# A change to a kernel

A Trainium2 kernel in Tile. Each change is traced through the code before it is run; then its result is given, and at the end why.

## The inputs

From the reference program:

~~~python
D_MODEL = 1024
BATCH = 1
SEQ = 1024
DEPTH = 1
DEC_BATCH = 1
DEC_SEQ = 64
PAST_LEN = 512
CHUNK = 64
N_HEADS_A = 16
N_KV_A = 4
HEAD_DIM_A = 64
GROUP_A = N_HEADS_A // N_KV_A
WINDOW = 128
WINDOW_CHUNKS = WINDOW // CHUNK
BAND = (WINDOW_CHUNKS + 1) * CHUNK
ROT_DIM = HEAD_DIM_A // 4
ROPE_THETA = 500000.0
WIDTH_A = N_HEADS_A * HEAD_DIM_A
KV_WIDTH_A = N_KV_A * HEAD_DIM_A
N_HEADS_B = 8
HEAD_DK_B = 128
HEAD_DV_B = 128
CONV_W = 4
QK_WIDTH_B = N_HEADS_B * HEAD_DK_B
WIDTH_B = N_HEADS_B * HEAD_DV_B
CONV_CH = 2 * QK_WIDTH_B + WIDTH_B
SPLITS = (WIDTH_A, KV_WIDTH_A, KV_WIDTH_A, WIDTH_A, CONV_CH, N_HEADS_B, N_HEADS_B, WIDTH_B, D_MODEL, D_MODEL)
D_IN = sum(SPLITS)
ALPHA = (2.0 * DEPTH) ** 0.25
BETA_INIT = (8.0 * DEPTH) ** -0.25
LN_EPS = 1e-5
RMS_EPS = 1e-6
L2_EPS = 1e-6
NEG_INF = -1e30
kernel_name = "hybrid_swa_sink_gated_deltanet_stream_step"
_first_inputs = setup_inputs
_narrow_inputs = setup_inputs
~~~

The reference program's inputs, by name, type and shape:

~~~text
x_prompt: float32 [1, 1024, 1024]
x_sample: float32 [1, 64, 1024]
cache_attn_k: float32 [1, 128, 4, 64]
cache_attn_v: float32 [1, 128, 4, 64]
state_conv: float32 [1, 3, 3072]
state_delta: float32 [1, 8, 128, 128]
w_in: float32 [1024, 8720]
attn_sinks: float32 [16]
conv_w: float32 [4, 3072]
a_log: float32 [8]
dt_bias: float32 [8]
delta_norm_w: float32 [128]
w_o_attn: float32 [1024, 1024]
w_o_delta: float32 [1024, 1024]
w_out: float32 [1024, 1024]
ln_g: float32 [1024]
ln_b: float32 [1024]
~~~

## The kernel

This version passes the check below. Parts that the changes do not touch are left out, as marked.

~~~python
import itertools
from contextlib import ExitStack, contextmanager
import numpy as np
import concourse.bacc as bacc
import concourse.bass as bass
import concourse.tile as tile
from concourse import mybir
from concourse.bass_utils import run_bass_kernel_spmd
F32 = mybir.dt.float32
F32R = mybir.dt.float32r
I32 = mybir.dt.int32
U8 = mybir.dt.uint8
AF = mybir.ActivationFunctionType
ALU = mybir.AluOpType
AX = mybir.AxisListType
PSUM = bass.MemoryType.PSUM
DRAM = bass.MemoryType.DRAM
D = 1024
SEQ = 1024
DEC = 64
NT = SEQ + DEC
KT = 8
PAST = 512
CH = 64
NCH = SEQ // CH + 1
NPAIR = 4
ALPHA = 2.0 ** 0.25
LN_EPS = 1e-5
RMS_EPS = 1e-6
L2_EPS = 1e-6
GROUPS = ((0, 384), (384, 384), (768, 320))
PBW = 6 * NT
EARLY, LATE = (0, 1, 2, 3, 4, 5, 6, 7), (2, 3, 4, 5, 6, 7, 0, 1)
KW = SEQ + 128 + DEC
NTILE_W = 2 + 8 + 8 + 8 + 8 + 32 + 16
SWAPMASK = [i + 8 if i < 8 else i - 8 if i < 16 else i for i in range(32)]
HS = (slice(0, 64), slice(64, 128))
SHORT = 2200
BLOCKS = 60000
NORM = 8000
STEP = (1800, 1600, 2200)
PROD = 4000
CGROUPS = ((0, 4), (4, 4), (8, 4), (12, 4), (16, 1))
class Build:
    def __init__(self, nc, tc, I, O):
        self.nc, self.tc, self.I, self.O = nc, tc, I, O
        self.n = 0
        self.order = EARLY
        self.hp = 0
        self.wn = 0
    def nm(self, s):
        self.n += 1
        return f"{s}_{self.n}"
    @contextmanager
    def urgent(self):
        tc = self.tc
        p = tc.cur_priority
        tc.cur_priority = self.hp
        yield
        self.hp = tc.cur_priority
        tc.cur_priority = p
    def t(self, pool, shape, tag, dt=F32, bufs=None):
        kw = {} if bufs is None else {"bufs": bufs}
        return pool.tile(shape, dt, tag=tag, name=self.nm(tag), **kw)
    def ps(self, shape=(128, 512)):
        return self.bgp.tile([128, 512], F32, tag="bg", name=self.nm("bg"), bufs=5)
    def pjt(self):
        return self.pjp.tile([128, 512], F32, tag="pj", name=self.nm("pj"), bufs=3)
    def split(self, hi, lo, raw):
        self.nc.scalar.activation(hi, raw, AF.Copy)
        self.nc.vector.tensor_tensor(lo, raw, hi.bitcast(F32), ALU.subtract)
    def rsqrt(self, out, a, tag, w):
        nc = self.nc
        ti = self.t(self.tiny, [128, w], tag + "i", I32)
        tf = self.t(self.tiny, [128, w], tag + "f")
        m = out.shape[0]
        ti, tf = ti[:m], tf[:m]
        nc.vector.tensor_scalar(ti, a.bitcast(I32), 1, None, ALU.logical_shift_right)
        nc.vector.tensor_scalar(out.bitcast(I32), ti, -1.0, float(0x5F3759DF), ALU.mult, ALU.add)
        for _ in range(3):
            nc.vector.tensor_tensor(tf, out, out, ALU.mult)
            nc.vector.scalar_tensor_tensor(tf, tf, -0.5, a, ALU.mult, ALU.mult)
            nc.vector.scalar_tensor_tensor(out, tf, 1.5, out, ALU.add, ALU.mult)
    def mm(self, o, l, r, start=True, stop=True):
        self.tc.keep_in_program_order(self.nc.tensor.matmul(o, l, r, start=start, stop=stop))
    def tr(self, o, x):
        self.tc.keep_in_program_order(self.nc.tensor.transpose(o, x, self.ident))
    def weave(self, chain, fill, scale=1.0):
        tc = self.tc
        need = 0
        base = tc.cur_priority
        lead, rest = base, base + 400_000
        for want in chain:
            lead = tc.cur_priority
            tc.cur_priority = rest
            need += want * scale
            while need > 0:
                n = next(fill, None)
# ... lines 99 to 106 left out
    def drain(work):
        for _ in work:
            pass
    def weights(self, parts=1):
        nc = self.nc
        with self.urgent():
            raw = self.t(self.wp, [128, KT, 128], "wraw", bufs=2)
            hi = self.t(self.wp, [128, KT, 128], "whi", F32R, bufs=2)
            lo = self.t(self.wp, [128, KT, 128], "wlo", F32R, bufs=2)
            for i in range(parts):
                k = slice(i * KT // parts, (i + 1) * KT // parts)
                nc.sync.dma_start(raw[:, k], self.I["w_tiles"][self.wn][:, k])
                self.split(hi[:, k], lo[:, k], raw[:, k])
            self.wn += 1
        return hi, lo
    def mm3(self, ps, hi, lo, kt, a, n, first, last):
        xk = self.ring[kt]
        self.mm(ps, hi[:, kt, :], xk[:, 0, a : a + n], first, False)
        yield n
        self.mm(ps, hi[:, kt, :], xk[:, 1, a : a + n], False, False)
        yield n
        self.mm(ps, lo[:, kt, :], xk[:, 0, a : a + n], False, last)
        yield n
    def project(self, evac, edge=False, w=None):
        hi, lo = w or self.weights()
        pss = [None] * 3
        if edge:
            for g, (a, n) in enumerate(GROUPS):
                pss[g] = self.pjt()
            for i, kt in enumerate(self.order):
                for g, (a, n) in enumerate(GROUPS):
                    yield from self.mm3(pss[g][:, :n], hi, lo, kt, a, n, i == 0, i == KT - 1)
            with self.urgent():
                for g, (a, n) in enumerate(GROUPS):
                    evac(g, a, n, pss[g][:, :n])
        else:
            for g, (a, n) in enumerate(GROUPS):
                ps = self.pjt()
                for kt in range(KT):
                    yield from self.mm3(ps[:, :n], hi, lo, kt, a, n, kt == 0, kt == KT - 1)
                evac(g, a, n, ps[:, :n])
    def load_x(self):
        nc = self.nc
        raw = self.t(self.pl, [128, KT, NT], "pl")
        self.ring = [self.t(self.rp, [128, 2, NT], "ring", F32R) for _ in range(KT)]
        self.w0 = []
        for g, (a, n) in enumerate(GROUPS):
            if g < 2:
                self.w0.append(self.weights(4 if g == 0 else 2))
            step = 1 if g == 0 else 2
            with self.urgent():
                for i, k in enumerate(range(0, KT, step)):
                    q = nc.scalar if i % 2 == 0 else nc.sync
                    q.dma_start(raw[:, k : k + step, a : a + n], self.I["xT"][k : k + step, :, a : a + n].rearrange("k p n -> p k n"))
                for kt in range(KT):
                    xk = self.ring[kt]
                    self.split(xk[:, 0, a : a + n], xk[:, 1, a : a + n], raw[:, kt, a : a + n])
    def fetch(self, src, raw, order=range(KT)):
        for kt in order:
            self.nc.sync.dma_start(raw[kt], src[kt])
    def refill(self, raw, src, order):
        self.order = order
        self.fetch(src, raw, [k for k in order if k < len(raw)])
        w = self.weights()
        raw = list(raw)
        while len(raw) < KT:
            raw.append(self.t(self.wp, [128, NT], "wraw", bufs=2))
            with self.urgent():
                self.fetch(src, raw, (len(raw) - 1,))
        self.reload(raw)
        return w
    def reload(self, raw):
        new = []
        for kt in self.order:
            with self.urgent():
                xk = self.t(self.rp, [128, 2, NT], "ring", F32R)
                self.split(xk[:, 0, :], xk[:, 1, :], raw[kt])
            new.append(xk)
        self.ring = [new[self.order.index(kt)] for kt in range(KT)]
    def consts(self):
        nc, I = self.nc, self.I
        cf = self.t(self.cp, [128, 2 * 128 + 2 * 64], "cf")
        nc.scalar.dma_start(cf, I["cf"])
        c = lambda i: cf[:, i * 128 : (i + 1) * 128]
        self.ident, self.stru2 = c(0), c(1)
        c = lambda i: cf[:, 256 + i * 64 : 256 + (i + 1) * 64]
        self.cmask, self.id64 = (c(i) for i in range(2))
# ... lines 194 to 197 left out
        sm = self.t(self.cp, [128, 24 * 4 + 24 * 3 + 4 + 4 + 1 + 8 + 12], "sm")
# ... lines 199 to 204 left out
        self.nsink = self.t(self.cp, [128, 4, 2], "nsink")
# ... lines 206 to 208 left out
        nc, I = self.nc, self.I
        wt = self.t(self.pl, [128, 2, KT, 272], "pl", F32R)
        hi, lo = wt[:, 0], wt[:, 1]
# ... lines 212 to 220 left out
        self.V = self.t(self.ap, [128, 9, 256], "V")
# ... lines 222 to 235 left out
    def gates(self, abt, cg):
# ... lines 237 to 248 left out
        W = [128, 4, NCH]
# ... lines 250 to 253 left out
        nc.scalar.activation(ex, aa, AF.Exp, scale=-1.0)
        nc.scalar.activation(aa, ex, AF.Ln, bias=1.0)
# ... lines 256 to 268 left out
        ps = self.ps()
# ... lines 270 to 278 left out
    def rope(self, ps, a, n, dst):
        nc = self.nc
        raw, sh = (self.t(self.rq, [128, 384], s, bufs=2) for s in ("rraw", "rsh"))
        nc.scalar.activation(raw[:, :n], ps, AF.Copy)
        nc.vector.stream_shuffle(sh[:, :n], raw[:, :n], SWAPMASK)
        nc.vector.tensor_tensor(sh[:, :n], sh[:, :n], self.sinT[:, a : a + n], ALU.mult)
        nc.vector.tensor_tensor(raw[:, :n], raw[:, :n], self.cosT[:, a : a + n], ALU.mult)
        for o, s, w in dst:
            r, t = raw[:, s : s + w], sh[:, s : s + w]
            if len(o.shape) == 3:
                r, t = (v.rearrange("p (c i) -> p c i", i=CH) for v in (r, t))
            nc.vector.tensor_tensor(o, r, t, ALU.add)
    def branch_a_keys(self):
        nc, I = self.nc, self.I
        self.kT = self.t(self.ap, [128, 2, KW], "kT")
        nc.scalar.dma_start(self.kT[:, :, SEQ : SEQ + 128], I["cache_k"])
        self.cv = self.t(self.ap, [128, 256], "cv")
        nc.scalar.dma_start(self.cv, I["cache_v"])
        self.rqp = rq = self.tc.tile_pool(name="rq", bufs=1)
# ... lines 298 to 301 left out
        for g, (a, n) in enumerate(GROUPS):
            for gp in range(2):
                ps = self.ps()[:, :n]
                for kt in range(KT):
                    self.drain(self.mm3(ps, *self.w0[gp], kt, a, n, kt == 0, kt == KT - 1))
                if g < 2:
                    dst = [(self.kT[:, gp, a : a + n], 0, n)]
                else:
                    w = SEQ - a
                    dst = [(self.kT[:, gp, a:SEQ], 0, w), (self.kT[:, gp, SEQ + 128 : KW], w, n - w)]
                self.rope(ps, a, n, dst)
    def branch_a_project(self, gates):
        nc = self.nc
        self.q = self.t(self.pl, [128, 4, NCH, 2, CH], "pl")
        for t in range(8):
            def ev(g, a, n, ps):
                self.rope(ps, a, n, [(self.q[:, t // 2, a // CH : (a + n) // CH, t % 2, :], 0, n)])
            work = self.project(ev)
            if t == 0:
                self.weave(gates, work)
# ... lines 322 to 324 left out
        for t in range(8):
            def ev(g, a, n, ps):
                th = self.t(self.mp, [128, 384], "gt", bufs=3)
                nc.scalar.activation(th[:, :n], ps, AF.Tanh, scale=0.5)
                nc.vector.scalar_tensor_tensor(self.sz[:, t, a : a + n], th[:, :n], 1.0, ps, ALU.add, ALU.mult)
            self.drain(self.project(ev))
        nc.sync.dma_start(self.O["o_nkp"], self.kT[:, :, SEQ - 128 : SEQ])
        nc.sync.dma_start(self.O["o_nks"], self.kT[:, :, KW - 128 : KW])
        nc.sync.dma_start(self.O["o_nvp"], self.V[:, 7, :])
        nc.sync.dma_start(self.O["o_nvs"][0:64], self.cv[64:128, :])
        nc.sync.dma_start(self.O["o_nvs"][64:128], self.V[0:64, 8, :])
    def gate_project(self, dst):
        nc = self.nc
        for t in range(8):
            def ev(g, a, n, ps):
                th = self.t(self.mp, [128, 384], "gt", bufs=3)
                nc.scalar.activation(th[:, :n], ps, AF.Tanh, scale=0.5)
                nc.sync.dma_start(dst[t, :, a : a + n], th[:, :n])
            yield from self.project(ev)
    def scores(self, cp, gp, hf):
        nc = self.nc
        g = 2 * gp + hf
        h0 = 64 * hf
        if cp == 8:
            spans = [(0, SEQ, 0, SEQ, 192)]
        elif cp == 0:
            spans = [(0, 0, 128, 0, 64), (1, 64, 64, 0, 128)]
        else:
            c = 2 * cp
            spans = [(0, c * 64, 0, (c - 2) * 64, 192), (1, c * 64 + 64, 0, (c - 1) * 64, 192)]
        nb = len(spans)
        mx, nm, es, sm = (self.t(self.at, [128, 2, 2], s, bufs=2) for s in ("mx", "nm", "es", "smm"))
        sc = []
        for u in range(2):
            ps = self.ps()
            for b, qc, off, k0, nk in spans:
                self.mm(
                    ps[:, b * 192 + off : b * 192 + off + nk],
                    self.q[h0 : h0 + 64, 2 * gp + u, qc // CH].rearrange("p i q -> p (i q)"),
                    self.kT[h0 : h0 + 64, gp, k0 : k0 + nk],
                )
            if cp == 0:
                for b, qc, off, k0, nk in spans:
                    nc.vector.tensor_reduce(mx[:, u, b : b + 1], ps[:, b * 192 + off : b * 192 + off + nk], AX.X, ALU.max)
            else:
                nc.vector.tensor_reduce(mx[:, u, :nb], ps[:, : 192 * nb].rearrange("p (b k) -> p b k", k=192), AX.X, ALU.max)
            sc.append(ps)
        ns = self.nsink[:, g, :, None].to_broadcast([128, 2, nb])
        nc.vector.scalar_tensor_tensor(nm[:, :, :nb], mx[:, :, :nb], -0.125, ns, ALU.mult, ALU.min)
        nc.vector.tensor_tensor(es[:, :, :nb], nm[:, :, :nb], ns, ALU.subtract)
        nc.scalar.activation(es[:, :, :nb], es[:, :, :nb], AF.Exp)
        P = self.t(self.at, [128, 2, 384], "P", bufs=2)
        for u in range(2):
            for b, qc, off, k0, nk in spans:
                lo, w = b * 192 + off, nk
                nc.scalar.activation(P[:, u, lo : lo + w], sc[u][:, lo : lo + w], AF.Exp, bias=nm[:, u, b : b + 1], scale=0.125, accum_out=sm[:, u, b : b + 1])
        nc.vector.tensor_tensor(sm[:, :, :nb], sm[:, :, :nb], es[:, :, :nb], ALU.add)
        nc.vector.reciprocal(sm[:, :, :nb], sm[:, :, :nb])
        for u in range(2):
            for b, qc, off, k0, nk in spans:
                lo, w = b * 192 + off, nk
                nc.vector.tensor_scalar(P[:, u, lo : lo + w], P[:, u, lo : lo + w], sm[:, u, b : b + 1], None, ALU.mult)
        return P
    def flip(self, cp, P):
        nc = self.nc
        PT = self.t(self.at, [128, 3, 2, 128], "PT", bufs=2)
        if cp == 0:
            parts = [(1, 128, 64), (2, 256, 128)]
        elif cp == 8:
            parts = [(0, 0, 128), (1, 128, 64)]
        else:
            parts = [(0, 0, 128), (1, 128, 128), (2, 256, 128)]
        for u in range(2):
            ps = self.pjt() if u else self.ps()
            for j, c0, w in parts:
                self.tr(ps[:w, j * 128 : (j + 1) * 128], P[:, u, c0 : c0 + w])
            ev = nc.vector.tensor_copy if u else nc.scalar.copy
            if 0 < cp < 8:
                ev(PT[:, :, u, :], ps[:, :384].rearrange("p (j m) -> p j m", m=128))
            else:
                for j, c0, w in parts:
                    ev(PT[:w, j, u, :], ps[:w, j * 128 : (j + 1) * 128])
        return PT
    def values(self, cp, gp, hf, PT, o):
        g = 2 * gp + hf
        vs = slice(g * 64, g * 64 + 64)
        r = lambda j, p: PT[p, j].rearrange("p u m -> p (u m)")
        full, lw, up = slice(0, 128), slice(0, 64), slice(64, 128)
        if cp == 8:
            terms = [[(self.cv[:, vs], r(0, full)), (self.V[lw, 8, vs], r(1, lw))]]
        elif cp == 0:
            terms = [[(self.V[lw, 0, vs], r(1, lw))], [(self.V[:, 0, vs], r(2, full))]]
        else:
            terms = [
                [(self.V[:, cp - 1, vs], r(0, full)), (self.V[lw, cp, vs], r(1, lw))],
                [(self.V[:, cp, vs], r(2, full)), (self.V[up, cp - 1, vs], r(1, up))],
            ]
        for b, tl in enumerate(terms):
            for i, (l, rr) in enumerate(tl):
                self.mm(o[b][HS[hf], :256], l, rr, i == 0, i == len(tl) - 1)
    def attention(self):
        nc = self.nc
        units = [(cp, gp, hf) for cp in range(9) for gp in range(2) for hf in range(2)]
        P, PT, o = {}, {}, None
        for i in range(len(units) + 2):
            if i > 1:
                cp, gp, hf = unit = units[i - 2]
                n = 1 if cp == 8 else 2
                if hf == 0:
                    o = [self.ps() for _ in range(n)]
                self.values(cp, gp, hf, PT.pop(unit), o)
                if hf == 1:
                    s = self.sz[:, 4 * gp : 4 * gp + 4, 128 * cp : 128 * cp + 64 * n].rearrange("p t (b q) -> p t b q", q=64)
                    for b in range(n):
                        nc.vector.tensor_tensor(s[:, :, b], o[b][:, :256].rearrange("p (t q) -> p t q", q=64), s[:, :, b], ALU.mult)
                    if gp == 1 and cp in (3, 7, 8):
                        lo, hi = {3: (0, 512), 7: (512, 1024), 8: (1024, NT)}[cp]
                        nc.sync.dma_start(self.prodA[:, :, lo:hi].rearrange("t p n -> p t n"), self.sz[:, :, lo:hi])
            if 0 < i <= len(units):
                unit = units[i - 1]
                PT[unit] = self.flip(unit[0], P.pop(unit))
            if i < len(units):
                P[units[i]] = self.scores(*units[i])
            yield 10100
    def pair_project(self, p, qkv):
        nc = self.nc
        for s in range(3):
            for h in range(2):
                ct = 8 * s + 2 * p + h
                prev = [None]
                def ev(g, a, n, ps, s=s, h=h, ct=ct, prev=prev):
                    pre = self.t(self.bp, [128, 390], "pre", bufs=2)
                    if g == 0:
                        nc.gpsimd.memset(pre[:, 0:3], 0.0)
                    else:
                        nc.gpsimd.tensor_copy(pre[:, 0:3], prev[0][:, 384:387])
                    if g < 2:
                        nc.scalar.activation(pre[:, 3 : 3 + n], ps, AF.Copy)
                        w = n
                    else:
                        nc.scalar.activation(pre[:, 3:259], ps[:, :256], AF.Copy)
                        nc.gpsimd.tensor_copy(pre[:, 259:262], self.sconv[:, ct, :])
                        nc.scalar.activation(pre[:, 262:326], ps[:, 256:320], AF.Copy)
                        w = 323
                        nc.gpsimd.tensor_copy(self.ncv[:, ct, 0, :], pre[:, 256:259])
                        nc.gpsimd.tensor_copy(self.ncv[:, ct, 1, :], pre[:, 323:326])
                    acc = self.t(self.bp, [128, 384], "acc", bufs=2)
                    th = self.t(self.mp, [128, 384], "gt", bufs=3)
                    cw = lambda j: self.convw[:, ct, j : j + 1]
                    nc.scalar.activation(acc[:, :w], pre[:, 0:w], AF.Copy, scale=cw(0))
                    for j in range(1, 4):
                        nc.vector.scalar_tensor_tensor(acc[:, :w], pre[:, j : j + w], cw(j), acc[:, :w], ALU.mult, ALU.add)
                    nc.scalar.activation(th[:, :w], acc[:, :w], AF.Tanh, scale=0.5)
                    for i, m in ((0, n),) if g < 2 else ((0, 256), (259, 64)):
                        c = (a + (i and 256)) // CH
                        o = qkv[:, s, c : c + m // CH, h, :]
                        v = lambda x: x[:, i : i + m].rearrange("p (c t) -> p c t", t=CH)
                        nc.vector.scalar_tensor_tensor(o, v(th), 1.0, v(acc), ALU.add, ALU.mult)
                    prev[0] = pre
                yield from self.project(ev)
                self.ready[p] += 1
    def zb_project(self, p):
        nc = self.nc
        for h in range(2):
            def ev(g, a, n, ps):
                th = self.t(self.mp, [128, 384], "gt", bufs=3)
                nc.scalar.activation(th[:, :n], ps, AF.Tanh, scale=0.5)
                nc.vector.scalar_tensor_tensor(th[:, :n], th[:, :n], 1.0, ps, ALU.add, ALU.mult)
                nc.sync.dma_start(self.zsd[2 * p + h, :, a : a + n], th[:, :n])
            yield from self.project(ev, edge=(p == NPAIR - 1 and h == 1))
    def decay(self, p, grp):
        nc = self.nc
        c0, n = grp
        S = [128, n, 64]
        gm = self.t(self.bp, [128, 4, 64], "w1k", bufs=3)
        nc.gpsimd.tensor_tensor(gm[:, :n], self.cmask[:, None, :].to_broadcast(S), self.g[:, p, c0 : c0 + n, None].to_broadcast(S), ALU.mult)
        ps = self.ps()
        self.mm(ps[:, : n * 64], self.stru2, gm[:, :n].rearrange("p c i -> p (c i)"))
        dt = self.t(self.bp, [128, 4, 64], "w1k", bufs=3)
        nc.scalar.activation(dt[:, :n].rearrange("p c i -> p (c i)"), ps[:, : n * 64], AF.Exp)
        nc.gpsimd.tensor_tensor(dt[:, :n], dt[:, :n], self.cmask[:, None, :].to_broadcast(S), ALU.mult)
        return dt
    def products(self, grp, qkv, d, dt):
        nc = self.nc
        c0, n = grp
        cs = slice(c0, c0 + n)
        S = [128, n, 64]
        ps = self.ps()
        for i in range(n):
            c = c0 + i
            for h in range(2):
                self.mm(ps[HS[h], i * 128 : i * 128 + 128], qkv[:, 1, c, h], qkv[:, 0:2, c, h])
        pv = ps[:, : n * 128].rearrange("p (c s i) -> p c s i", s=2, i=64)
        dg = self.t(self.bp, [128, 4, 64], "w1k", bufs=3)
        nc.vector.tensor_tensor(dg[:, :n], pv[:, :, 1, :], self.id64[:, None, :].to_broadcast(S), ALU.mult)
        nc.vector.tensor_reduce(d["ss"][:, cs], dg[:, :n], AX.X, ALU.add)
        nc.vector.tensor_tensor(d["P"][:, cs], pv[:, :, 0, :], dt[:, :n], ALU.mult)
        nc.vector.tensor_tensor(d["MT"][:, cs], pv[:, :, 1, :], dt[:, :n], ALU.mult)
    def blocks(self, p, d):
        nc = self.nc
        MT = d["MT"]
        W = [128, NCH]
        rk, F, nF, nk = (self.t(self.bp, W, s, bufs=2) for s in ("rk", "F", "nF", "nk"))
        ss = d["ss"]
        nc.vector.tensor_scalar(ss, ss, 4 * L2_EPS, None, ALU.add)
        self.rsqrt(rk, ss, "r17", NCH)
        nc.vector.scalar_tensor_tensor(nk, ss, 0.5, rk, ALU.mult, ALU.mult)
        nc.vector.tensor_tensor(F, rk, rk, ALU.mult)
        nc.vector.tensor_tensor(F, F, self.beta[:, p], ALU.mult)
        nc.vector.tensor_scalar(nF, F, -1.0, None, ALU.mult)
        d["F"], d["nk"] = F, nk
        nc.vector.tensor_tensor(MT, MT, nF[:, :, None].to_broadcast([128, NCH, 64]), ALU.mult)
        w2 = lambda: self.t(self.bp, [128, 512], "t2k", bufs=6)
        z = w2()
        nc.gpsimd.memset(z, 0.0)
        zi = z.rearrange("p (i c) -> p i c", c=32)[:, :, :NCH]
        for b in range(4):
            blk = MT[:, :, 16 * b : 16 * b + 16].rearrange("p c i -> p i c")
            if b == 0:
                nc.vector.tensor_scalar(zi, blk, self.m4[:, 0:1], None, ALU.mult)
            else:
                nc.vector.scalar_tensor_tensor(zi, blk, self.m4[:, b : b + 1], zi, ALU.mult, ALU.add)
        mu = w2()
        nc.vector.transpose(mu, z)
        mu = mu.rearrange("p (i b j) -> p i b j", b=2, j=16)
        tf = w2()
        nc.gpsimd.memset(tf, 0.0)
        T = tf.rearrange("p (b i j) -> p b i j", b=2, j=16)
        for b in range(2):
            nc.gpsimd.memset(tf[:, 256 * b : 256 * b + 256 : 17], 1.0)
        tmp = w2().rearrange("p (b i j) -> p b i j", b=2, j=16)
        for i in range(1, 16):
            t = tmp[:, :, :i, :i]
            nc.vector.tensor_tensor(t, T[:, :, :i, :i].rearrange("p b j c -> p b c j"),
                                    mu[:, i, :, None, :i].to_broadcast([128, 2, i, i]), ALU.mult)
            nc.vector.tensor_reduce(T[:, :, i, :i], t, AX.X, ALU.add)
        for nm, pat in (("XC", "p b i j -> p j b i"), ("UC", "p b i j -> p i b j")):
            a, o = w2(), self.t(self.bp, [128, 512], nm, bufs=1)
            nc.scalar.activation(a.rearrange("p (x b y) -> p x b y", b=2, y=16), T.rearrange(pat), AF.Copy)
            nc.vector.transpose(o, a)
            d[nm] = o.rearrange("p (j c) -> p c j", c=32)
    def prep(self, p, grp, qkv, d, e):
        nc = self.nc
        c0, n = grp
        cs = slice(c0, c0 + n)
        q2, k2, v2 = (qkv[:, s] for s in range(3))
        MT = d["MT"]
        X, V = (self.t(self.bp, [128, 4, 32], s) for s in ("X", "V"))
        Y = self.t(self.bp, [128, 4, 32], "Y", bufs=2)
        U, P = (self.t(self.bp, [128, 4, 128], s, bufs=2) for s in ("U", "PB"))
        Q = [slice(32 * k, 32 * k + 32) for k in range(4)]
        def spread(dst, src, m, w):
            S = [128, n, m.shape[1], w]
            nc.gpsimd.tensor_tensor(dst[:, :n].rearrange("p c (b j) -> p c b j", j=w), src[:, :, None, :].to_broadcast(S),
                                    m[:, None, :, None].to_broadcast(S), ALU.mult)
        def mul(l, r, quads=(0, 1, 2, 3), shift=0):
            ps = self.ps()
            for i in range(n):
                for q in quads:
                    self.mm(ps[Q[q + shift], i * 32 : i * 32 + 32], l(q, i), r[Q[q], i, :])
            return ps[:, : n * 32].rearrange("p (c i) -> p c i", i=32)
        def turn(t):
            ps = self.ps()
            for i in range(n):
                self.tr(ps[:, i * 128 : (i + 1) * 128], t[:, c0 + i].rearrange("p h t -> p (h t)"))
            return ps[:, : n * 128].rearrange("p (c d) -> p c d", d=128)
        B = [128, n, 128]
        spread(X, d["XC"][:, cs], self.m16, 16)
        spread(V, d["UC"][:, cs], self.m16, 16)
        ps = turn(k2)
        e["kd"] = self.t(self.bp, [128, 4, 128], "t2k", bufs=6)
        nc.vector.tensor_tensor(e["kd"][:, :n], ps, self.kd[:, p, cs, None].to_broadcast(B), ALU.mult)
        yield SHORT
        y = mul(lambda q, i: MT[Q[q], c0 + i, 32 * (q % 2) : 32 * (q % 2) + 32], X)
        nc.scalar.activation(Y[:, :n], y, AF.Copy)
        yield SHORT
        zu = mul(lambda q, i: Y[Q[q], i, :], V)
        z = mul(lambda q, i: V[Q[q], i, :], Y)
        nc.vector.copy_predicated(X[:, :n], self.masks[:, 0, None, :].to_broadcast([128, n, 32]), z)
        nc.vector.copy_predicated(V[:, :n], self.masks[:, 1, None, :].to_broadcast([128, n, 32]), zu)
        ps = turn(v2)
        e["vs"] = self.t(self.bp, [128, 4, 128], "t2k", bufs=6)
        nc.vector.tensor_tensor(e["vs"][:, :n], ps, d["nk"][:, cs, None].to_broadcast(B), ALU.mult)
        yield SHORT
        y = mul(lambda q, i: MT[Q[q], c0 + i, 32:64], X, (0, 2), 1)
        spread(U, V[:, :n], self.m32, 32)
        spread(P, d["P"][:, cs], self.m64, 64)
        e["P"] = P
        Y = self.t(self.bp, [128, 4, 32], "Y", bufs=2)
        for q in (1, 3):
            nc.scalar.activation(Y[Q[q], :n], y[Q[q]], AF.Copy)
        yield SHORT
        zu = mul(lambda q, i: Y[Q[q], i, :], V, (1, 3), -1)
        for q in (0, 2):
            nc.vector.tensor_copy(U[Q[q], :n, 32 * q + 32 : 32 * q + 64], zu[Q[q]])
        e["U"] = U
        ps = turn(q2)
        junk = self.t(self.bp, [128, 128], "junk", bufs=1)
        for i in range(n):
            nc.scalar.activation(junk, ps[:, i], AF.Square, accum_out=d["ssq"][:, c0 + i : c0 + i + 1])
        yield SHORT
    def step(self, p, c, i, e, qkv, S, d, out):
        nc = self.nc
        q2, k2 = qkv[:, 0], qkv[:, 1]
        if S is not None:
            ks = self.ps()
            for h in range(2):
                self.mm(ks[HS[h], 0:128], k2[:, c, h], S[:, h, :])
            for h in range(2):
                self.mm(ks[HS[h], 128:256], q2[:, c, h], S[:, h, :])
            R = self.t(self.bp, [128, 128], "R", bufs=2)
            nc.vector.scalar_tensor_tensor(R, ks[:, 0:128], self.negc[:, p, c : c + 1], e["vs"][:, i], ALU.mult, ALU.add)
            qs = self.t(self.bp, [128, 128], "qs", bufs=2)
            nc.scalar.activation(qs, ks[:, 128:256], AF.Copy, scale=self.egc[:, p, c : c + 1])
            yield STEP[0]
        else:
            R = e["vs"][:, i]
        vt = self.ps()
        self.mm(vt[:, 0:128], e["U"][:, i, :], R)
        vn = self.t(self.bp, [128, 128], "vn", bufs=2)
        nc.scalar.activation(vn, vt[:, 0:128], AF.Copy, scale=d["F"][:, c : c + 1])
        yield STEP[1]
        Sn = self.t(self.bp, [128, 2, 128], "S", bufs=2)
        for h in range(2):
            kv = self.ps()
            self.mm(kv[:, 0:128], e["kd"][HS[h], i, :], vn[HS[h], :])
            if S is None:
                nc.vector.tensor_copy(Sn[:, h], kv[:, 0:128])
            else:
                nc.vector.scalar_tensor_tensor(Sn[:, h], S[:, h], self.egl[h][:, p, c : c + 1], kv[:, 0:128], ALU.mult, ALU.add)
        pv = self.ps()
        self.mm(pv[:, 0:128], e["P"][:, i, :], vn)
        o = q2[:, c].rearrange("p h t -> p (h t)")
        pvv = pv[:, 0:128]
        if S is None:
            nc.vector.tensor_copy(o, pvv)
        else:
            nc.vector.tensor_tensor(o, qs, pvv, ALU.add)
        junk = self.t(self.bp, [128, 128], "junk", bufs=1)
        nc.scalar.activation(junk, o, AF.Square, accum_out=d["sso"][:, c : c + 1])
        out.append(Sn)
        yield STEP[2]
    def ahead(self, p, qkv, d):
        nc = self.nc
        for s in ("ss", "ssq", "sso"):
            d[s] = self.t(self.bp, [128, NCH], s, bufs=2)
        d["S0"] = self.t(self.bp, [128, 2, 128], "S0")
        nc.sync.dma_start(d["S0"], self.I["state_delta"][2 * p : 2 * p + 2].rearrange("h d e -> d h e"))
        for s in ("P", "MT"):
            d[s] = self.t(self.bp, [128, NCH, 64], s, bufs=1)
        dt = self.decay(p, CGROUPS[0])
        yield PROD
        for gi, grp in enumerate(CGROUPS):
            nxt = self.decay(p, CGROUPS[gi + 1]) if gi < 4 else None
            self.products(grp, qkv, d, dt)
            dt = nxt
            yield PROD
        self.blocks(p, d)
        yield BLOCKS
    def steps(self, p, qkv, d):
        nc = self.nc
        e = {}
        yield from self.prep(p, CGROUPS[0], qkv, d, e)
        out = [None]
        for gi, (c0, n) in enumerate(CGROUPS):
            nxt = {}
            side = self.prep(p, CGROUPS[gi + 1], qkv, d, nxt) if gi < 4 else iter(())
            for i in range(n):
                S = d["S0"] if gi == 4 else out[-1]
                for want in self.step(p, c0 + i, i, e, qkv, S, d, out):
                    next(side, None)
                    yield want
            self.drain(side)
            e = nxt
            if gi >= 3:
                nc.scalar.dma_start(self.O["o_nd"][gi - 3, 2 * p : 2 * p + 2].rearrange("h d e -> d h e"), out[-1])
    def norm(self, p, qkv, d):
        nc = self.nc
        ssq, sso = d["ssq"], d["sso"]
        rq, ro = (self.t(self.bp, [128, NCH], s, bufs=2) for s in ("rq", "ro"))
        nc.vector.tensor_scalar(ssq, ssq, 4 * L2_EPS, None, ALU.add)
        self.rsqrt(rq, ssq, "r17", NCH)
# ... lines 707 to 713 left out
        yield NORM
        for c0, n in CGROUPS:
            on, zs = (self.t(self.bp, [128, 4, 128], "t2k", bufs=6) for _ in range(2))
            zv = zs.rearrange("p c d -> p (c d)")[:, : n * 128].rearrange("p (h m) -> p h m", h=2)
            hc = (slice(2 * p, 2 * p + 2), slice(None), slice(c0 * 64, (c0 + n) * 64))
            nc.scalar.dma_start(zv, self.zsd[hc].rearrange("h p m -> p h m"))
            for i in range(n):
                c = c0 + i
                nc.scalar.activation(on[:, i], q2[:, c].rearrange("p h t -> p (h t)"), AF.Copy, scale=ro[:, c : c + 1])
            yield SHORT
            ps = self.ps()
# ... lines 725 to 734 left out
    def both(a, b):
        a = iter(a)
        for w in b:
            yield from itertools.islice(a, 2)
            yield w
        yield from a
    def out_a(self, w):
        nc = self.nc
        for t in range(8):
            def ev(g, a, n, ps):
                tg = self.t(self.mp, [128, 384], "gt", bufs=3)
                nc.sync.dma_start(tg[:, :n], self.gA[t, :, a : a + n])
                nc.vector.scalar_tensor_tensor(tg[:, :n], tg[:, :n], 1.0, ps, ALU.add, ALU.mult)
                nc.sync.dma_start(self.hA[t, :, a : a + n], tg[:, :n])
            yield from self.project(ev, edge=t in (0, 7), w=None if t else w)
    def out_b(self, w):
# ... lines 751 to 753 left out
        for t in range(8):
            def ev(g, a, n, ps):
                tg = self.t(self.mp, [128, 384], "gt", bufs=3)
                ha = self.t(self.fp, [128, 384], "ha", bufs=2)
                nc.sync.dma_start(ha[:, :n], self.hA[t, :, a : a + n])
                nc.sync.dma_start(tg[:, :n], self.gB[t, :, a : a + n])
                nc.vector.scalar_tensor_tensor(tg[:, :n], tg[:, :n], 1.0, ps, ALU.add, ALU.mult)
                nc.vector.tensor_tensor(self.h[:, t, a : a + n], ha[:, :n], tg[:, :n], ALU.add)
# ... lines 762 to 769 left out
        nc, I = self.nc, self.I
# ... lines 771 to 824 left out
    def run(self):
        tc = self.tc
        with ExitStack() as es:
            pool = lambda name, **kw: es.enter_context(tc.tile_pool(name=name, bufs=1, **kw))
            self.cp = pool("cp")
            self.tiny = pool("tiny")
            self.rp = es.enter_context(tc.tile_pool(name="rp", bufs=8))
# ... lines 832 to 835 left out
            self.prodA, self.prodB, self.gA, self.gB, self.zsd, self.hA = (
                dp.tile([8, 128, NT], F32, tag=s, name=s) for s in ("prodA", "prodB", "gA_d", "gB_d", "zs_d", "hA_d"))
            self.hp = tc.cur_priority
            tc.cur_priority = self.hp + 1_000_000
            with tc.tile_pool(name="mp", bufs=1) as self.mp:
                with tc.tile_pool(name="pla", bufs=2) as self.pl:
                    self.load_x()
                    self.consts()
                    with tc.tile_pool(name="ap", bufs=1) as self.ap:
# ... lines 845 to 847 left out
                        with tc.tile_pool(name="at", bufs=1) as self.at:
                            self.weave(self.attention(), gates)
                        self.drain(gates)
                with tc.tile_pool(name="plb", bufs=2) as self.plb:
                    with tc.tile_pool(name="bp", bufs=1) as self.bp:
# ... lines 853 to 867 left out
                with tc.tile_pool(name="plc", bufs=2) as self.pl:
                    with tc.tile_pool(name="fp", bufs=1) as self.fp:
                        self.drain(self.out_b(w))
                        self.final()
OUTS = {
# ... lines 873 to 880 left out
def q_channels():
    t = []
    for gp in range(2):
        for i in range(4):
            t.append(np.concatenate([np.arange(64) + 64 * (4 * (2 * gp + hf) + i) for hf in range(2)]))
    return t
# ... lines 887 to 900 left out
    same = (i[:, None] // 64) == (i[None, :] // 64)
# ... lines 902 to 909 left out
    cmask, id64 = f(j >= p), f(p == j)
# ... lines 911 to 916 left out
def kernel(x_prompt, x_sample, cache_attn_k, cache_attn_v, state_conv, state_delta, w_in, attn_sinks, conv_w,
# ... lines 918 to 922 left out
    qc = q_channels()
# ... lines 924 to 932 left out
    tiles = [lay(w[:, np.concatenate(cols)], len(cols))]
    tiles.append(lay(a(w_o_attn)[np.concatenate(qc)], 8))
    tiles.append(lay(a(w_o_delta), 8))
    ev, od = np.arange(0, 8, 2), np.arange(1, 8, 2)
# ... lines 937 to 963 left out
    I = {k: nc.dram_tensor(k, v.shape, mybir.dt.from_np(v.dtype), kind="ExternalInput").ap() for k, v in ins.items()}
    O = {k: nc.dram_tensor(k, s, F32, kind="ExternalOutput").ap() for k, s in OUTS.items()}
# ... lines 966 to 969 left out
    nk = lambda v: c(v.reshape(2, 64, 2, 128).transpose(3, 2, 0, 1)).reshape(1, 128, 4, 64)
# ... lines 971 to 975 left out
~~~

## The check

Each version is built for the chip and then run in the instruction-level simulator with its race detector on. The run must end, and the outputs must be finite and agree with the reference within bounds. A version can fail by a data race, a semaphore race, a deadlock, NaN or inf, wrong values, a read of memory that it has not written, or a refusal by the build. The simulator fills memory that was never written with NaN and refuses most reads of bytes that still belong to an earlier tile. Tile gives a tile its slot at its first write; tiles of one tag take their slots in the order in which the code first writes them, while other ready work may be reordered; a deadlock over slots is found when the kernel is built. The race detector takes semaphore waits and drains, with what follows from them, as order. Queue order serves between TensorE's matmuls and transposes, except in the row-tile case below; on another engine it does not order a compute instruction's write after an earlier compute instruction's read, whatever the distance. It also counts as data races, when nothing orders them, two engines on one PSUM bank and 32-partition quadrant, reads included; two matmuls from different row tiles of one tiling mode into one bank and quadrant; and two Pool instructions in which different Q7 cores both read or both write the same 16 partitions, the cores being counted from each operand's start partition. A wait on an engine's compute instruction covers its earlier compute instructions. Most reads of SBUF or PSUM bytes last written under another tensor's name are refused, padding included.

## Change 1, to the kernel above

~~~diff
--- before.py
+++ after.py
@@ -1,5 +1,5 @@
 import itertools
-from contextlib import ExitStack, contextmanager
+from contextlib import ExitStack, contextmanager, nullcontext
 import numpy as np
 import concourse.bacc as bacc
 import concourse.bass as bass
@@ -36,7 +36,7 @@
 SWAPMASK = [i + 8 if i < 8 else i - 8 if i < 16 else i for i in range(32)]
 HS = (slice(0, 64), slice(64, 128))
 SHORT = 2200
-BLOCKS = 60000
+BLOCKS = (65000, 65000, 65000, 70000)
 NORM = 8000
 STEP = (1800, 1600, 2200)
 PROD = 4000
@@ -127,12 +127,12 @@
         yield n
         self.mm(ps, lo[:, kt, :], xk[:, 0, a : a + n], False, last)
         yield n
-    def project(self, evac, edge=False, w=None):
+    def project(self, evac, edge=False, w=None, soon=False):
         hi, lo = w or self.weights()
         pss = [None] * 3
         if edge:
             for g, (a, n) in enumerate(GROUPS):
-                pss[g] = self.pjt()
+                pss[g] = self.ps() if w else self.pjt()
             for i, kt in enumerate(self.order):
                 for g, (a, n) in enumerate(GROUPS):
                     yield from self.mm3(pss[g][:, :n], hi, lo, kt, a, n, i == 0, i == KT - 1)
@@ -144,7 +144,8 @@
                 ps = self.pjt()
                 for kt in range(KT):
                     yield from self.mm3(ps[:, :n], hi, lo, kt, a, n, kt == 0, kt == KT - 1)
-                evac(g, a, n, ps[:, :n])
+                with self.urgent() if soon else nullcontext():
+                    evac(g, a, n, ps[:, :n])
     def load_x(self):
         nc = self.nc
         raw = self.t(self.pl, [128, KT, NT], "pl")
@@ -341,10 +342,8 @@
                 nc.scalar.activation(th[:, :n], ps, AF.Tanh, scale=0.5)
                 nc.sync.dma_start(dst[t, :, a : a + n], th[:, :n])
             yield from self.project(ev)
-    def scores(self, cp, gp, hf):
-        nc = self.nc
-        g = 2 * gp + hf
-        h0 = 64 * hf
+    def scores(self, cp, gp, u):
+        nc = self.nc
         if cp == 8:
             spans = [(0, SEQ, 0, SEQ, 192)]
         elif cp == 0:
@@ -354,36 +353,35 @@
             spans = [(0, c * 64, 0, (c - 2) * 64, 192), (1, c * 64 + 64, 0, (c - 1) * 64, 192)]
         nb = len(spans)
         mx, nm, es, sm = (self.t(self.at, [128, 2, 2], s, bufs=2) for s in ("mx", "nm", "es", "smm"))
-        sc = []
-        for u in range(2):
-            ps = self.ps()
-            for b, qc, off, k0, nk in spans:
+        sc = [self.ps() for _ in range(2)]
+        for b, qc, off, k0, nk in spans:
+            for hf in range(2):
                 self.mm(
-                    ps[:, b * 192 + off : b * 192 + off + nk],
-                    self.q[h0 : h0 + 64, 2 * gp + u, qc // CH].rearrange("p i q -> p (i q)"),
-                    self.kT[h0 : h0 + 64, gp, k0 : k0 + nk],
+                    sc[hf][:, b * 192 + off : b * 192 + off + nk],
+                    self.q[HS[hf], 2 * gp + u, qc // CH].rearrange("p i q -> p (i q)"),
+                    self.kT[HS[hf], gp, k0 : k0 + nk],
                 )
+        for hf, ps in enumerate(sc):
             if cp == 0:
                 for b, qc, off, k0, nk in spans:
-                    nc.vector.tensor_reduce(mx[:, u, b : b + 1], ps[:, b * 192 + off : b * 192 + off + nk], AX.X, ALU.max)
+                    nc.vector.tensor_reduce(mx[:, hf, b : b + 1], ps[:, b * 192 + off : b * 192 + off + nk], AX.X, ALU.max)
             else:
-                nc.vector.tensor_reduce(mx[:, u, :nb], ps[:, : 192 * nb].rearrange("p (b k) -> p b k", k=192), AX.X, ALU.max)
-            sc.append(ps)
-        ns = self.nsink[:, g, :, None].to_broadcast([128, 2, nb])
+                nc.vector.tensor_reduce(mx[:, hf, :nb], ps[:, : 192 * nb].rearrange("p (b k) -> p b k", k=192), AX.X, ALU.max)
+        ns = self.nsink[:, 2 * gp : 2 * gp + 2, u, None].to_broadcast([128, 2, nb])
         nc.vector.scalar_tensor_tensor(nm[:, :, :nb], mx[:, :, :nb], -0.125, ns, ALU.mult, ALU.min)
         nc.vector.tensor_tensor(es[:, :, :nb], nm[:, :, :nb], ns, ALU.subtract)
         nc.scalar.activation(es[:, :, :nb], es[:, :, :nb], AF.Exp)
         P = self.t(self.at, [128, 2, 384], "P", bufs=2)
-        for u in range(2):
+        for hf, ps in enumerate(sc):
             for b, qc, off, k0, nk in spans:
-                lo, w = b * 192 + off, nk
-                nc.scalar.activation(P[:, u, lo : lo + w], sc[u][:, lo : lo + w], AF.Exp, bias=nm[:, u, b : b + 1], scale=0.125, accum_out=sm[:, u, b : b + 1])
+                k = slice(b * 192 + off, b * 192 + off + nk)
+                nc.scalar.activation(P[:, hf, k], ps[:, k], AF.Exp, bias=nm[:, hf, b : b + 1], scale=0.125, accum_out=sm[:, hf, b : b + 1])
         nc.vector.tensor_tensor(sm[:, :, :nb], sm[:, :, :nb], es[:, :, :nb], ALU.add)
         nc.vector.reciprocal(sm[:, :, :nb], sm[:, :, :nb])
-        for u in range(2):
+        for hf in range(2):
             for b, qc, off, k0, nk in spans:
-                lo, w = b * 192 + off, nk
-                nc.vector.tensor_scalar(P[:, u, lo : lo + w], P[:, u, lo : lo + w], sm[:, u, b : b + 1], None, ALU.mult)
+                k = slice(b * 192 + off, b * 192 + off + nk)
+                nc.vector.tensor_scalar(P[:, hf, k], P[:, hf, k], sm[:, hf, b : b + 1], None, ALU.mult)
         return P
     def flip(self, cp, P):
         nc = self.nc
@@ -394,46 +392,45 @@
             parts = [(0, 0, 128), (1, 128, 64)]
         else:
             parts = [(0, 0, 128), (1, 128, 128), (2, 256, 128)]
-        for u in range(2):
-            ps = self.pjt() if u else self.ps()
+        for hf in range(2):
+            ps = self.pjt() if hf else self.ps()
             for j, c0, w in parts:
-                self.tr(ps[:w, j * 128 : (j + 1) * 128], P[:, u, c0 : c0 + w])
-            ev = nc.vector.tensor_copy if u else nc.scalar.copy
+                self.tr(ps[:w, j * 128 : (j + 1) * 128], P[:, hf, c0 : c0 + w])
+            ev = nc.vector.tensor_copy if hf else nc.scalar.copy
             if 0 < cp < 8:
-                ev(PT[:, :, u, :], ps[:, :384].rearrange("p (j m) -> p j m", m=128))
+                ev(PT[:, :, hf, :], ps[:, :384].rearrange("p (j m) -> p j m", m=128))
             else:
                 for j, c0, w in parts:
-                    ev(PT[:w, j, u, :], ps[:w, j * 128 : (j + 1) * 128])
+                    ev(PT[:w, j, hf, :], ps[:w, j * 128 : (j + 1) * 128])
         return PT
-    def values(self, cp, gp, hf, PT, o):
-        g = 2 * gp + hf
-        vs = slice(g * 64, g * 64 + 64)
-        r = lambda j, p: PT[p, j].rearrange("p u m -> p (u m)")
+    def values(self, cp, gp, u, PT, o):
         full, lw, up = slice(0, 128), slice(0, 64), slice(64, 128)
         if cp == 8:
-            terms = [[(self.cv[:, vs], r(0, full)), (self.V[lw, 8, vs], r(1, lw))]]
+            terms = [[(self.cv, full, 0), (self.V[:, 8], lw, 1)]]
         elif cp == 0:
-            terms = [[(self.V[lw, 0, vs], r(1, lw))], [(self.V[:, 0, vs], r(2, full))]]
+            terms = [[(self.V[:, 0], lw, 1)], [(self.V[:, 0], full, 2)]]
         else:
             terms = [
-                [(self.V[:, cp - 1, vs], r(0, full)), (self.V[lw, cp, vs], r(1, lw))],
-                [(self.V[:, cp, vs], r(2, full)), (self.V[up, cp - 1, vs], r(1, up))],
+                [(self.V[:, cp - 1], full, 0), (self.V[:, cp], lw, 1)],
+                [(self.V[:, cp], full, 2), (self.V[:, cp - 1], up, 1)],
             ]
         for b, tl in enumerate(terms):
-            for i, (l, rr) in enumerate(tl):
-                self.mm(o[b][HS[hf], :256], l, rr, i == 0, i == len(tl) - 1)
+            for i, (v, p, j) in enumerate(tl):
+                for hf in range(2):
+                    g = 2 * gp + hf
+                    self.mm(o[b][HS[hf], 128 * u : 128 * u + 128], v[p, g * 64 : g * 64 + 64], PT[p, j, hf], i == 0, i == len(tl) - 1)
     def attention(self):
         nc = self.nc
-        units = [(cp, gp, hf) for cp in range(9) for gp in range(2) for hf in range(2)]
+        units = [(cp, gp, u) for cp in range(9) for gp in range(2) for u in range(2)]
         P, PT, o = {}, {}, None
         for i in range(len(units) + 2):
             if i > 1:
-                cp, gp, hf = unit = units[i - 2]
+                cp, gp, u = unit = units[i - 2]
                 n = 1 if cp == 8 else 2
-                if hf == 0:
+                if u == 0:
                     o = [self.ps() for _ in range(n)]
-                self.values(cp, gp, hf, PT.pop(unit), o)
-                if hf == 1:
+                self.values(cp, gp, u, PT.pop(unit), o)
+                if u == 1:
                     s = self.sz[:, 4 * gp : 4 * gp + 4, 128 * cp : 128 * cp + 64 * n].rearrange("p t (b q) -> p t b q", q=64)
                     for b in range(n):
                         nc.vector.tensor_tensor(s[:, :, b], o[b][:, :256].rearrange("p (t q) -> p t q", q=64), s[:, :, b], ALU.mult)
@@ -491,16 +488,21 @@
                 nc.scalar.activation(th[:, :n], ps, AF.Tanh, scale=0.5)
                 nc.vector.scalar_tensor_tensor(th[:, :n], th[:, :n], 1.0, ps, ALU.add, ALU.mult)
                 nc.sync.dma_start(self.zsd[2 * p + h, :, a : a + n], th[:, :n])
-            yield from self.project(ev, edge=(p == NPAIR - 1 and h == 1))
-    def decay(self, p, grp):
-        nc = self.nc
+            last = p == NPAIR - 1
+            yield from self.project(ev, edge=last and h == 1, soon=last)
+    def logs(self, p, grp):
         c0, n = grp
         S = [128, n, 64]
-        gm = self.t(self.bp, [128, 4, 64], "w1k", bufs=3)
-        nc.gpsimd.tensor_tensor(gm[:, :n], self.cmask[:, None, :].to_broadcast(S), self.g[:, p, c0 : c0 + n, None].to_broadcast(S), ALU.mult)
+        gm = self.t(self.bp, [128, 4, 64], "w1k", bufs=4)
+        self.nc.gpsimd.tensor_tensor(gm[:, :n], self.cmask[:, None, :].to_broadcast(S), self.g[:, p, c0 : c0 + n, None].to_broadcast(S), ALU.mult)
+        return gm
+    def decay(self, grp, gm):
+        nc = self.nc
+        n = grp[1]
+        S = [128, n, 64]
         ps = self.ps()
         self.mm(ps[:, : n * 64], self.stru2, gm[:, :n].rearrange("p c i -> p (c i)"))
-        dt = self.t(self.bp, [128, 4, 64], "w1k", bufs=3)
+        dt = self.t(self.bp, [128, 4, 64], "w1k", bufs=4)
         nc.scalar.activation(dt[:, :n].rearrange("p c i -> p (c i)"), ps[:, : n * 64], AF.Exp)
         nc.gpsimd.tensor_tensor(dt[:, :n], dt[:, :n], self.cmask[:, None, :].to_broadcast(S), ALU.mult)
         return dt
@@ -515,7 +517,7 @@
             for h in range(2):
                 self.mm(ps[HS[h], i * 128 : i * 128 + 128], qkv[:, 1, c, h], qkv[:, 0:2, c, h])
         pv = ps[:, : n * 128].rearrange("p (c s i) -> p c s i", s=2, i=64)
-        dg = self.t(self.bp, [128, 4, 64], "w1k", bufs=3)
+        dg = self.t(self.bp, [128, 4, 64], "w1k", bufs=4)
         nc.vector.tensor_tensor(dg[:, :n], pv[:, :, 1, :], self.id64[:, None, :].to_broadcast(S), ALU.mult)
         nc.vector.tensor_reduce(d["ss"][:, cs], dg[:, :n], AX.X, ALU.add)
         nc.vector.tensor_tensor(d["P"][:, cs], pv[:, :, 0, :], dt[:, :n], ALU.mult)
@@ -619,7 +621,7 @@
             nc.vector.tensor_copy(U[Q[q], :n, 32 * q + 32 : 32 * q + 64], zu[Q[q]])
         e["U"] = U
         ps = turn(q2)
-        junk = self.t(self.bp, [128, 128], "junk", bufs=1)
+        junk = self.t(self.bp, [128, 4, 64], "w1k", bufs=4).rearrange("p c i -> p (c i)")[:, :128]
         for i in range(n):
             nc.scalar.activation(junk, ps[:, i], AF.Square, accum_out=d["ssq"][:, c0 + i : c0 + i + 1])
         yield SHORT
@@ -660,7 +662,7 @@
             nc.vector.tensor_copy(o, pvv)
         else:
             nc.vector.tensor_tensor(o, qs, pvv, ALU.add)
-        junk = self.t(self.bp, [128, 128], "junk", bufs=1)
+        junk = self.t(self.bp, [128, 4, 64], "w1k", bufs=4).rearrange("p c i -> p (c i)")[:, :128]
         nc.scalar.activation(junk, o, AF.Square, accum_out=d["sso"][:, c : c + 1])
         out.append(Sn)
         yield STEP[2]
@@ -672,15 +674,20 @@
         nc.sync.dma_start(d["S0"], self.I["state_delta"][2 * p : 2 * p + 2].rearrange("h d e -> d h e"))
         for s in ("P", "MT"):
             d[s] = self.t(self.bp, [128, NCH, 64], s, bufs=1)
-        dt = self.decay(p, CGROUPS[0])
+        gm = self.logs(p, CGROUPS[0])
+        yield PROD
+        dt = self.decay(CGROUPS[0], gm)
+        gm = self.logs(p, CGROUPS[1])
         yield PROD
         for gi, grp in enumerate(CGROUPS):
-            nxt = self.decay(p, CGROUPS[gi + 1]) if gi < 4 else None
+            nxt = self.decay(CGROUPS[gi + 1], gm) if gi < 4 else None
             self.products(grp, qkv, d, dt)
             dt = nxt
+            if gi < 3:
+                gm = self.logs(p, CGROUPS[gi + 2])
             yield PROD
         self.blocks(p, d)
-        yield BLOCKS
+        yield BLOCKS[p]
     def steps(self, p, qkv, d):
         nc = self.nc
         e = {}
~~~

### Trace

1. Hunks, in order.
- `BLOCKS` becomes a 4-tuple; `nullcontext` is imported.
- `project`: edge banks come from tag "bg" (`bufs=5`) when `w` is given; `soon` runs `evac` under `urgent`.
- `scores`: the unit's third index is `u`; `hf` runs inside; `sc[hf]` are two "bg" banks; `nsink` index changes.
- `flip`: rename of `u` to `hf`.
- `values`: outputs `o[b][HS[hf], 128*u : 128*u+128]`, 128 columns each.
- `attention`: units `(cp, gp, u)`.
- `zb_project`: `soon=last`.
- `decay` split into `logs` (Pool) and `decay`; tag "w1k" goes from 3 to 4 slots.
- `junk` moves from tag "junk" to "w1k" in `prep` and `step`.
- `ahead`: `logs` runs one group earlier, one more yield, `BLOCKS[p]`.

2. Score matmuls. Do two row tiles write one bank? `hf=0` takes operands from partitions 0-63, `hf=1` from 64-127: two row tiles, now issued alternately. For cp=1, gp=0, u=0: b=0 writes `sc[0][:, 0:192]` and `sc[1][:, 0:192]`, b=1 writes `[192:384]` of each. Each `sc[hf]` is its own live [128, 512] fp32 tile, a whole bank, and receives one row tile only. For cp=0 the written columns are 128:192 and 192:320, and the reduces and Exp read exactly those; cp=8 has 0:192. `sc = [self.ps() for _ in range(2)]` closes it.

3. Head mapping. Before, (hf, u) used `q[hf half, 2*gp+u]`, `kT[hf half, gp]`, `nsink[:, 2*gp+hf, u]`. Now `nsink[:, 2*gp:2*gp+2, u, None]` has shape [128, 2, 1], indexed by hf, matching `mx[:, hf, :nb]`; for gp=1, u=1, hf=0 it is `nsink[:, 2, 1]` in both forms. `P[:, hf, k]`, `nm`, `sm` all carry hf in the middle dim. The stride of 2 elements lies on a free dim, legal for VectorE.

4. `flip`. `PT[:w, j, hf, :]` is written for cp=0 at j=1 (rows 0:64) and j=2 (all rows); for cp=8 at j=0 (all) and j=1 (0:64). `values` reads (lw,1), (full,2) for cp=0 and (full,0), (lw,1) for cp=8. Every read lies in written rows.

5. `values` layout. Old moving operand `(u m)` put u at columns 128u..128u+128 on partitions `HS[hf]`; the new output names the same cells, with `v[p, g*64:g*64+64]` as [K, 64] and `PT[p, j, hf]` as [K, 128]. The final multiply reads `o[b][:, :256]` only `if u == 1`, after both column halves on both partition halves are written.

6. Written-bits in `o[b]`. The Trainium skill, "PSUM — Partial Sum Buffer", says a first matmul clears the bits, not the data, of the whole bank on the quadrants it writes. For cp=1, b=0, u=0 the order is: i=0 hf=0 start (quadrants 0-1), i=0 hf=1 start (quadrants 2-3), i=1 hf=0 add, i=1 hf=1 add. The second start touches other quadrants, so the first group's bits survive. Unit u=1 then starts on columns 128:256 and clears the bits of columns 0:128, whose group is finished and whose data stays. No matmul without start returns to those columns. Each `mm` is kept in program order.

7. Row tiles in `o[b]`. Do two row tiles of one mode meet in a bank and quadrant? For 0<cp<8, `o[0]` gets K=128 and K=64 at `lw`; `o[1]` gets K=128 and K=64 at `up`. Across both u and both hf, the 64-row matmuls of one bank share one row position: `lw` for b=0, `up` for b=1. cp=0 gives `o[0]` only `lw`, `o[1]` only `full`; cp=8 gives `full` and `lw`. The `terms` table keeps `lw` and `up` in separate banks.

8. "bg" slots in attention. Per trip: `values` takes 2 on even trips, `flip` 1, `scores` 2. Trip 2: o0, o1, flip, sc0, sc1 make 5. Trip 3: o0, o1 are finished by the u=1 matmuls and freed by the multiply, written before `flip` and `scores`. The flip bank of trip 2 frees on its ScalarE copy, the score banks on their Exp. At `sc[1]` of an even trip the holders are o0, o1, flip, sc0, leaving the fifth slot, whose earlier holder was released by work already issued. On the last trips, cp=8, n=1 lowers the count. The peak is 5 of 5. The woven `gate_project` uses "pj", as `w` is None there.

9. Edge with `w`. In `out_a`, t=0 has edge and `w`, so three "bg" banks are held through 72 matmuls; t=7 has `w=None` and stays on "pj". If `norm` is woven against it, its printed part takes one bank per group, `ps = self.ps()`, leaving 3 + 1 of 5. What `out_a` is woven with, and the rest of `norm`, are left out. `evac` reads `pss[g][:, :n]`, all written with start at i=0.

10. `soon`. It alters `cur_priority` for the Tanh, the VectorE multiply and the store to `zsd`; data dependences stay with Tile. `th` ("gt", 3 slots) is still first written in code order, and its release needs only its own bank and store.

11. "w1k" in `ahead`, by first write. gm0; dt0, gm1 (gm0 frees at its matmul). gi=0: dt1 (gm1 frees), dg, then gm2; live at peak dt0, dt1, dg. gi=1: gm2, dt1, then dt2; gm2 frees, dg joins: 3 needed, plus gm3 after. gi=2 likewise, writing gm4. gi=3: `decay(CGROUPS[4], gm4)` with n=1, reading `gm[:, :1]`, which `logs` wrote with n=1. gi=4: no decay. Every gm matches its group, and four slots cover it.

12. Pool neighbours. `logs` writes gm right after the Pool multiply on dt; both read `cmask` from partition 0, all operands starting there, so each core keeps its own 16 partitions.

13. `junk` in "w1k". Shape [128, 128] fp32 from 256 columns, written by ScalarE and never read. Does it starve the tag when `steps` of one pair runs beside `ahead` of another? Across a yield `ahead` holds at most one dt and one gm, two slots. In `prep` the junk is written n times within one segment; in `step` once. Each frees once its Square finishes, so 2 + 1 is below 4. A reused slot waits on the earlier tile's release, which covers all its accessors. The weave in `run` is left out.

14. Space. "w1k" gains 1024 bytes a partition, "junk" gives back 512: net +512. The total cannot be formed from the printed lines. PSUM stays 5 + 3 = 8 banks. `BLOCKS[p]` has four entries for p in 0..3; other uses in left-out lines cannot be seen.

15. Weighing. No traced step reaches a fault. The riskiest new access is the u=1 start matmul into `o[b]` and the interleaved hf groups, closed by `o[b][HS[hf], 128 * u : 128 * u + 128]` putting open groups in disjoint quadrants. Residual risks, in order: a slot cycle on "bg" with unseen woven work, then SBUF space. The version is expected to pass.

Verdict before the run: it passes the check (chance of passing: 80 in 100).

### Result

The version passed the check.

## Why change 1 passed

A near version failed with a data race:

~~~text
PsumBankConflict: PSUM bank conflict (core 0): PE WRITE(bg_321_2690) and the earlier PE WRITE(bg_321_2690) both use PSUM bank 4, partitions 0-31, and nothing orders them: the earlier instruction is PE instruction #1748 and engine PE is only synchronized with PE instructions through #1714. PSUM collision: two Tensor Engine matmuls from different row tiles (stationary operands at SBUF partitions 0 and 64, tiling mode 64x64) write the same PSUM bank quadrant (partitions 0-63 and 0-63) without ordering. The PE array runs different row tiles of one tiling mode concurrently; on trn2 this is NRT error 1004 (PSUM_COLLISION) at 4 or more fp32 columns per matmul and silently wrong sums at 1-2 columns. [cut]
~~~

From that version to this one:

~~~diff
--- before.py
+++ after.py
@@ -419,5 +419,5 @@
                 for hf in range(2):
                     g = 2 * gp + hf
-                    self.mm(o[HS[hf], 256 * b + 128 * u : 256 * b + 128 * u + 128], v[p, g * 64 : g * 64 + 64], PT[p, j, hf], i == 0, i == len(tl) - 1)
+                    self.mm(o[b][HS[hf], 128 * u : 128 * u + 128], v[p, g * 64 : g * 64 + 64], PT[p, j, hf], i == 0, i == len(tl) - 1)
     def attention(self):
         nc = self.nc
@@ -429,10 +429,10 @@
                 n = 1 if cp == 8 else 2
                 if u == 0:
-                    o = self.ps()
+                    o = [self.ps() for _ in range(n)]
                 self.values(cp, gp, u, PT.pop(unit), o)
                 if u == 1:
                     s = self.sz[:, 4 * gp : 4 * gp + 4, 128 * cp : 128 * cp + 64 * n].rearrange("p t (b q) -> p t b q", q=64)
                     for b in range(n):
-                        nc.vector.tensor_tensor(s[:, :, b], o[:, 256 * b : 256 * b + 256].rearrange("p (t q) -> p t q", q=64), s[:, :, b], ALU.mult)
+                        nc.vector.tensor_tensor(s[:, :, b], o[b][:, :256].rearrange("p (t q) -> p t q", q=64), s[:, :, b], ALU.mult)
                     if gp == 1 and cp in (3, 7, 8):
                         lo, hi = {3: (0, 512), 7: (512, 1024), 8: (1024, NT)}[cp]
~~~

The weakest place is the output of `values`. For 0<cp<8 the `terms` table gives b=0 a 64-row matmul with operands at `lw` and b=1 one with operands at `up`: row tiles at SBUF partitions 0 and 64, both writing `HS[hf]`. The rule comes from the message and agrees with the Trainium skill, "PSUM — Partial Sum Buffer": different row tiles of one tiling mode must not write one bank and quadrant unordered.

`o = [self.ps() for _ in range(n)]` with `o[b][HS[hf], 128 * u : 128 * u + 128]` keeps it right. Each b owns a bank, so a bank's 64-row matmuls share one row position. The kernel before the change was protected by the same list of banks.

The near version took one bank, `o = self.ps()`, and placed b at column `256 * b`. The message reports two writes to `bg_321_2690`, bank 4, stationary operands at partitions 0 and 64, mode 64x64, outputs on partitions 0-63. That likely is the `lw` term of b=0 and the `up` term of b=1 at hf=0; the message does not name them. Disjoint columns gave no protection. The message puts the chip effect at error 1004; neither version on the chip: not run.

The trace in hindsight. Step 7 decided it: `lw` and `up` land in separate banks. Step 2 gives one false range: for cp=0 the span `(1, 64, 64, 0, 128)` writes columns 256:384 (192 + 64, then 128 wide), not 192:320. The reduces and the Exp use the same column expression, so the step's conclusion stands. Step 15 named the written-bits of `o[b]` as the riskiest access; the near version's run points instead at the row-tile risk that step 7 closed. Steps 9, 13 and 14 rested on left-out lines (`norm`, `weave`, `run`, the SBUF total, other uses of `BLOCKS`), as did the fifth slot in step 8. The pass settles those doubts for the build and the simulator: no slot cycle on "bg" or "w1k", and the net 512 bytes fit.

To carry over. When a change reorders matmuls or reassigns their PSUM outputs, list for each bank and quadrant the start partitions and tiling modes of the stationary operands; two different row positions of one tiling mode need separate PSUM tiles, or a wait or an explicit drain between them, even where their columns are disjoint.
